# Adaptive-norm layer: gated recurrence, biased attention and product-key expert mixture

A Trainium2 kernel in raw Bass, and a series of changes to it. Each change is traced through the code, then its result is given.

SP streams weight blocks through two `raw` slots, and each block is split into two pieces: ACT rounds a high part into `w_hi`, and DVE or Pool subtracts it into `w_lo`. PE multiplies high and low parts in three matmuls per term and counts finished pieces in `piece_used`, which frees the four piece slots for ACT. Blocks 0 to 33 carry the projections, attention, gated recurrence and output mix, while DVE sums the 48 `ada` tiles into `acc` and PE turns those sums into `gt1`, `mod2` and `gt2_row`. The residual `x1` and the second gate are then spilled to HBM so that the large buffer `W` can reuse their bytes for the expert layer. Explicit semaphores order all engines and DMAs, and `link` and `mark` make DVE wait for its own earlier results.

## The inputs

The reference program's inputs, by name, type and shape:

~~~text
x: float32 [1, 256, 1024]
c: float32 [1, 1024]
w_ada: float32 [1, 1024, 6144]
b_ada: float32 [1, 6144]
w_in: float32 [1, 1024, 5632]
w_branch_a: float32 [1, 512, 1024]
w_branch_b: float32 [1, 512, 1024]
w_out: float32 [1, 1024, 1024]
hgrn_lb: float32 [2, 512]
hgrn_norm_g: float32 [1, 512]
ln1_g: float32 [1, 1024]
ln1_b: float32 [1, 1024]
peer_wq: float32 [1, 1024, 1024]
peer_subkeys: float32 [1, 8, 2, 128, 64]
peer_u: float32 [1, 16384, 1024]
peer_v: float32 [1, 16384, 1024]
ln2_g: float32 [1, 1024]
ln2_b: float32 [1, 1024]
~~~

## The kernel

This version passes the check below. Parts that the changes do not touch are left out, as marked.

~~~python
from contextlib import ExitStack
import concourse.bass as bass
from concourse import mybir
P = 128
F32 = mybir.dt.float32
F32R = mybir.dt.float32r
U32 = mybir.dt.uint32
I32 = mybir.dt.int32
ALU = mybir.AluOpType
ACT = mybir.ActivationFunctionType
AX = mybir.AxisListType.X
T = 256
TT = T // P
D = 1024
KC = D // P
HEADS = 8
DH = 64
HG = 4
CH = 64
NCH = T // CH
NK = 128
PH = 8
TOPK = 16
ALPHA = 2.0 ** 0.25
LN_EPS = 1e-5
RMS_EPS = 1e-6
NEG = -3.0e38
FAR = 1.0e30
HF, HQ, HI, HGATE, QA, KA, VA, GA, GB = 0, 2, 4, 6, 8, 10, 12, 14, 18
BRANCH, WOUT, WQ, NA = 22, 26, 30, 34
NATURAL = set(range(HI, HI + 2)) | set(range(HGATE, HGATE + 2)) | set(range(VA, VA + 2)) | set(range(WOUT, WQ))
DVE_EVAC = set(range(HQ, HQ + 2)) | set(range(HGATE, HGATE + 2)) | set(range(BRANCH, WQ))
NG = NK // 2
G1 = NG // 2
U0 = NA
U2 = U0 + G1 + 1
STEPS = NG - 1 - G1
V2 = U2 + 2 * STEPS
S_RAW, S_PIECE = 2, 4
S_OH = 4
GROUPS = T // 4
ADA_W, ADA_SLOTS = 1024, 4
ADA_TILES = 6 * D // ADA_W * KC
ADA_THIRD = ADA_TILES // 3
def ada_tile(t):
    third, r = divmod(t, ADA_THIRD)
    k, half = (r % KC, r // KC) if third == 0 else divmod(r, 2)
    return third, k, half
def evac_count(b):
    mine = b in DVE_EVAC
    return sum(1 for x in range(b + 1) if (x in DVE_EVAC) == mine)
def ada_at(b):
    first = ADA_THIRD
    out = []
    for x in range(2, 22):
        n = 2 if x < 14 else 1
        if x == b:
            out = list(range(first, first + n))
        first += n
    assert first == ADA_TILES
    return out
def layer(nc, xT_d, x_d, c_d, w_ada_d, b_ada_d, ws_d, lb_d, norm_g_d, ln1_g_d, ln1_b_d, ln1_cols_d,
          keys_d, u_d, v_d, ln2_g_d, ln2_b_d, x1_d, gt2_d, out_d):
    with ExitStack() as ctx:
        base = nc.sbuf_base + (-nc.sbuf_base) % 64
        def sb(name, at, shape, dt=F32):
            return nc.alloc_sbuf_tensor_at(name, [P] + list(shape), dt, offset=base + 4 * at)
        def sem(name):
            return ctx.enter_context(nc.semaphore(name))
# ... lines 70 to 74 left out
        SM, AR = 16384, 17408
        small_at = [SM]
        def small(name, n, dt=F32):
            at = small_at[0]
            small_at[0] += -(-n // 8) * 8
            assert small_at[0] <= AR
            return sb(name, at, [n], dt)
# ... lines 82 to 131 left out
        dist = sb("dist", AR + 17024, [3 * P])
        xT = sb("xT", AR + 17408, [KC, T])
        sig_a = sb("sig_a", AR + 17408, [KC, T])
        sig_b = sb("sig_b", AR + 19456, [KC, T])
        ada = sb("ada", AR + 21504, [ADA_SLOTS, ADA_W])
        acc = sb("acc", AR + 25600, [2, 2 * ADA_W])
        x_nat = sb("x_nat", AR + 21504, [TT, D])
        ln1_g = sb("ln1_g", AR + 23552, [D])
        ln1_b = sb("ln1_b", AR + 24576, [D])
        norm_g = sb("norm_g", AR + 29696, [HG * P])
        scan_m = sb("scan_m", AR + 30208, [HG * T])
        m_hi = sb("m_hi", AR + 30208, [KC, T], F32R)
        m_lo = sb("m_lo", AR + 32256, [KC, T], F32R)
        yaT = sb("yaT", AR + 34304, [HG, T])
        gt1 = sb("gt1", AR + 4096, [D])
        gt2_row = sb("gt2_row", AR + 5120, [D])
        br_a = sb("br_a", AR + 6144, [2 * T])
        br_b = sb("br_b", AR + 6656, [2 * T])
        mix = sb("mix", AR + 7168, [2 * T])
        x1 = sb("x1", AR + 25600, [TT, D])
        h2f = sb("h2f", AR + 20480, [KC, T])
        score = sb("score", AR + 16384, [TT * PH, 2 * NK])
        qpT = sb("qpT", AR + 20480, [PH, T])
        keys = sb("keys", AR + 27648, [PH, 2 * NK])
        R0 = AR + 29696
        s_in = sb("s_in", R0, [2, NK])
# ... lines 158 to 172 left out
        W = sb("W", AR, [NK, T])
# ... lines 174 to 188 left out
        def bank(name):
            return ctx.enter_context(nc.psum_tensor(name, [P, 512], F32))
# ... lines 191 to 241 left out
        def dest(n):
            return raw[:, n % S_RAW].rearrange("p h n -> p (h n)")
        def u_src(g):
            return u_d[bass.ds(g, 1)].rearrange("a p n -> p (a n)")
        def v_src(g):
            return v_d[bass.ds(g, 1)].rearrange("a p n -> p (a n)")
        @block.sync
        def _(sp):
            def raw_free(n):
                sp.wait_ge(hi_ready, 2 * n - 2)
                sp.wait_ge(lo_ready, 2 * n - 2)
            def load_block(n):
                if n >= S_RAW:
                    raw_free(n)
                sp.dma_start(dest(n), ws_d[n]).then_inc(raw_landed[n % S_RAW], 16)
            def load_ada(t):
                third, k, half = ada_tile(t)
                if t >= ADA_SLOTS:
                    sp.wait_ge(ada_done, t - ADA_SLOTS + 1)
                col = third * 2 * ADA_W + half * ADA_W
                sp.dma_start(ada[:, t % ADA_SLOTS], w_ada_d[k * P:(k + 1) * P, col:col + ADA_W]) \
                    .then_inc(ada_landed[t % ADA_SLOTS], 16)
            def load_bias(g):
                sp.wait_ge(acc_cleared, g + 1)
                sp.dma_start(acc[0:1, g % 2], b_ada_d[0:1, g * 2 * ADA_W:(g + 1) * 2 * ADA_W]) \
                    .then_inc(bias_landed[g], 16)
# ... lines 268 to 276 left out
                load_ada(t)
            load_block(0)
            load_block(1)
            load_bias(1)
            sp.dma_start(norm_g[:, :], norm_g_d.partition_broadcast(P)).then_inc(norm_landed, 16)
            for b in range(2, NA):
                for t in ada_at(b):
                    if t == 2 * ADA_THIRD:
                        load_bias(2)
                    load_ada(t)
                load_block(b)
                if b == BRANCH + 2:
                    sp.wait_ge(ada_done, ADA_TILES)
                    sp.dma_start(x_nat[:, :, :], x_d.rearrange("(a p) n -> p a n", p=P)).then_inc(x_landed, 16)
                    sp.dma_start(ln1_g[:, :], ln1_g_d.partition_broadcast(P)).then_inc(x_landed, 16)
                    sp.dma_start(ln1_b[:, :], ln1_b_d.partition_broadcast(P)).then_inc(x_landed, 16)
                    sp.dma_start(ln_cols[:, :], ln1_cols_d).then_inc(x_landed, 16)
                if b == WOUT + 1:
                    sp.wait_ge(keys_cleared, 1)
                    for half in range(2):
                        q = slice(half * DH, (half + 1) * DH)
                        sp.dma_start(keys[q, :, half * NK:(half + 1) * NK], keys_d[q]).then_inc(keys_landed, 16)
            with sp.Fori(0, G1 // 2) as i:
                for e in range(2):
                    raw_free(2 * i + (U0 + e))
                    sp.dma_start(dest(U0 + e), u_src(2 * i + e)).then_inc(raw_landed[(U0 + e) % S_RAW], 16)
            raw_free(U0 + G1)
            sp.dma_start(dest(U0 + G1), u_src(G1)).then_inc(raw_landed[(U0 + G1) % S_RAW], 16)
            with sp.Fori(0, STEPS) as q:
                raw_free(2 * q + U2)
                sp.dma_start(dest(U2), u_src(q + (G1 + 1))).then_inc(raw_landed[U2 % S_RAW], 16)
                raw_free(2 * q + (U2 + 1))
                sp.dma_start(dest(U2 + 1), v_src(q + G1)).then_inc(raw_landed[(U2 + 1) % S_RAW], 16)
            raw_free(V2)
            sp.dma_start(dest(V2), v_src(NG - 1)).then_inc(raw_landed[V2 % S_RAW], 16)
            with sp.Fori(0, G1 // 2) as i:
                for e in range(2):
                    raw_free(2 * i + (V2 + 1 + e))
                    sp.dma_start(dest(V2 + 1 + e), v_src(2 * i + e)).then_inc(raw_landed[(V2 + 1 + e) % S_RAW], 16)
            for t in range(TT):
                sp.wait_ge(z2_ready, t + 1)
# ... lines 318 to 320 left out
        def _(pool):
            n = [0]
            def link(ins):
                n[0] += 1
                ins.then_inc(pool_chain, 1)
                pool.wait_ge(pool_chain, n[0])
            for g in range(2):
                nc.gpsimd.memset(acc[:, g], 0.0).then_inc(acc_cleared, 1)
            nc.gpsimd.memset(ones_pp[:, :], 1.0)
            nc.gpsimd.memset(ones_col[:, :], 1.0).then_inc(consts, 1)
            link(nc.gpsimd.memset(ident[:, :], 0.0))
            nc.gpsimd.affine_select(out=ident[:, :], in_=ident[:, :], compare_op=ALU.not_equal, fill=1.0,
                                    base=0, pattern=[[-1, P]], channel_multiplier=1).then_inc(consts, 1)
            link(nc.gpsimd.iota(dist[:, 0:P].bitcast(I32), pattern=[[-1, P]], base=0, channel_multiplier=1))
            link(nc.gpsimd.iota(dist[:, P:3 * P].bitcast(I32), pattern=[[-1, 2 * P]], base=P, channel_multiplier=1))
# ... lines 336 to 338 left out
            nc.gpsimd.affine_select(out=dist[:, P:3 * P], in_=dist[:, P:3 * P], compare_op=ALU.is_ge, fill=FAR,
                                    base=P, pattern=[[-1, 2 * P]], channel_multiplier=1).then_inc(consts, 1)
            link(nc.gpsimd.iota(iota[:, :].bitcast(I32), pattern=[[1, P]], base=0, channel_multiplier=0))
            nc.gpsimd.tensor_copy(iota[:, :], iota[:, :].bitcast(I32)).then_inc(consts, 1)
            link(nc.gpsimd.memset(scan_m[:, :], 1.0))
            nc.gpsimd.memset(scan_m[:, :].rearrange("p (n c) -> p n c", c=CH)[:, :, 0:1], 0.0).then_inc(consts, 1)
            nc.gpsimd.memset(aT[:, :, :, :], 0.0).then_inc(consts, 1)
            pool.wait_ge(mod1_ready, 1)
            nc.gpsimd.memset(acc[:, 0], 0.0).then_inc(acc_cleared, 1)
            pool.wait_ge(aT_copied, TT)
            nc.gpsimd.affine_select(out=aT[:, :, :, :].rearrange("p a h t -> p (a h) t"),
                                    in_=aT[:, :, :, :].rearrange("p a h t -> p (a h) t"),
                                    compare_op=ALU.is_ge, fill=0.0, base=0,
                                    pattern=[[0, TT * HG], [1, P]], channel_multiplier=-1).then_inc(aT_ready, 1)
            pool.wait_ge(mod2_done, 1)
            pool.wait_ge(gt1_done, 1)
            nc.gpsimd.memset(keys[:, :, :], 0.0).then_inc(keys_cleared, 1)
            pool.wait_ge(gt2_ready, 1)
            pool.dma_start(gt2_d, gt2_row[0:1, :]).then_inc(gt2_spilled, 16)
            pool.wait_ge(x1_ready, TT)
            pool.dma_start(x1_d.rearrange("(a p) n -> p a n", p=P), x1[:, :, :]).then_inc(x1_spilled, 16)
            pool.wait_ge(gt2_spilled, 16)
            pool.wait_ge(x1_spilled, 16)
            pool.wait_ge(lo_ready, 2 * U0 + 2)
            with pool.Fori(0, G1 // 2) as i:
                for n0 in (U0 + 1, U0 + 2):
                    for e in range(2):
                        m0 = (2 * n0 + e) % S_PIECE
                        pool.wait_ge(hi_ready, 4 * i + (2 * n0 + e + 1))
                        nc.gpsimd.nop(nofuse=True)
                        nc.gpsimd.tensor_tensor(w_lo[:, m0], raw[:, n0 % S_RAW, e], w_hi[:, m0].bitcast(F32), ALU.subtract) \
                            .then_inc(lo_ready, 1)
            pool.wait_ge(g_hi_taken, 4)
            start = n[0]
            with pool.Fori(0, GROUPS // S_OH) as i:
                for e in range(S_OH):
                    pool.wait_ge(oh_used, S_OH * i + (e + 1))
                    nc.gpsimd.tensor_copy(j_col[:, 2 * e:2 * e + 2], idx[:, 1, bass.ds(4 * S_OH * i + (4 * e + 2), 2)]).then_inc(pool_chain, 1)
                    pool.wait_ge(pool_chain, S_OH * i + (start + e + 1))
                    nc.gpsimd.nop(nofuse=True)
                    for y in range(2):
                        last = nc.gpsimd.tensor_scalar(oh_j[e][:, 2 + y], iota[:, :], j_col[:, 2 * e + y:2 * e + y + 1], None,
                                                       ALU.is_equal)
                    last.then_inc(ohj_ready, 1)
            pool.wait_ge(piece_used, 2 * V2 + 2)
            pool.dma_start(x1_b[:, :, :], x1_d.rearrange("(a p) n -> p a n", p=P)).then_inc(end_landed, 16)
            pool.dma_start(gt2_b[:, :], gt2_d.rearrange("a n -> (a n)").partition_broadcast(P)).then_inc(end_landed, 16)
# ... lines 386 to 388 left out
        def _(act):
            def copy(out, in_, **kw):
                return nc.scalar.activation(out, in_, ACT.Copy, **kw)
            def split_hi(n, landed, slot_block):
                s = slot_block % S_RAW
                act.wait_ge(raw_landed[s], landed)
                for e in range(2):
                    m = 2 * n + e
                    if not isinstance(m, int) or m >= S_PIECE:
                        act.wait_ge(piece_used, m - S_PIECE + 1)
                    copy(w_hi[:, (2 * slot_block + e) % S_PIECE], raw[:, s, e]).then_inc(hi_ready, 1)
# ... lines 400 to 403 left out
            for b in range(NA):
# ... lines 405 to 450 left out
                if b == 16:
                    for t, src in enumerate((px[3], pv[0])):
                        act.wait_ge(aT_done, t + 1)
                        if t == 0:
                            act.wait_ge(consts, 6)
                        for c in range(2):
                            q = slice(c * CH, (c + 1) * CH)
                            last = copy(aT[q, t, :, c * CH:(c + 1) * CH],
                                        src[q, :].rearrange("p (h t) -> p h t", h=HG)[:, :, c * CH:(c + 1) * CH])
                        last.then_inc(aT_copied, 1)
                if b == 17:
                    for t, src in enumerate((pv[1], px[3])):
                        act.wait_ge(kl_done, t + 1)
                        copy(kl_nat[:, t], src[:, :].rearrange("p (h t) -> p h t", h=HG)).then_inc(kl_ready, 1)
                if b == 21:
                    for t, src in enumerate((px[3], pv[0])):
                        act.wait_ge(o_done, t + 1)
                        copy(o_nat[:, t], src[:, :]).then_inc(o_copied, 1)
                    act.wait_ge(ss_ready, 1)
                    nc.scalar.activation(rms[:, :], sumsq[:, :], ACT.Sqrt).then_inc(rms_ready, 1)
                h = b - 15
                if 0 <= h < HEADS:
                    act.wait_ge(s_max, h + 1)
                    x = h % 2
                    for t, q in enumerate((slice(0, P), slice(P, 3 * P))):
                        last = nc.scalar.activation(prob[:, x, q], prob[:, x, q], ACT.Exp,
# ... lines 477 to 479 left out
                h = b - 16
                if 0 <= h < HEADS:
                    act.wait_ge(pT_done, h + 1)
                    if h >= 1:
                        act.wait_ge(pv_done, h)
                    copy(pT[:, :], px[1][:, 0:3 * P]).then_inc(pT_ready, 1)
                for h in range(1, HEADS, 2):
                    if b == min(h + 17, 23):
                        act.wait_ge(pv_done, h + 1)
                        copy(yaT[:, h // 2], px[2][:, 0:T]).then_inc(ya_copied, 1)
                if b == 23:
                    act.wait_ge(ya_copied, HEADS // 2)
                    copy(a_hi[:, 0:4], yaT[:, :, :]).then_inc(act_hi, 1)
                    for t, src in enumerate((pv[1], px[3])):
# ... lines 494 to 504 left out
                if e == WOUT + 1:
                    act.wait_ge(consts, 1)
                    nc.scalar.activation(warm[:, :], ones_col[:, :], ACT.Sqrt)
                if e == WOUT + 3:
                    act.wait_ge(var_ready, 1)
                    nc.scalar.activation(std[:, :], std[:, :], ACT.Sqrt).then_inc(std_ready, 1)
                    act.wait_ge(mod2_ln_ready, 1)
                    act.wait_ge(x1T_done, 1)
# ... lines 513 to 529 left out
                for t in range(TT):
                    act.wait_ge(score_done, 2 * c + t + 1)
                    copy(score[:, t * PH + 2 * c:t * PH + 2 * c + 2],
                         px[(2 * c + t) % 4][:, :].rearrange("p (h n) -> p h n", h=2)).then_inc(score_copied, 1)
            act.wait_ge(score_copied, PH)
            act.wait_ge(gt2_spilled, 16)
            def load_scores(i):
                copy(s_in[:, :, :].rearrange("p a n -> p (a n)"),
                     score[:, bass.ds(i, 1)].rearrange("p a n -> p (a n)")).then_inc(s_in_ready, 1)
            def gelu_pair(i, e):
                act.wait_ge(piece_used, 4 * i + (2 * (U0 + e) + 2))
                nc.scalar.activation(W[:, bass.ds(4 * i + 2 * e, 2)],
                                     pw[e][:, :].rearrange("p (j t) -> p j t", j=2), ACT.Gelu).then_inc(u_taken, 1)
# ... lines 543 to 554 left out
                gelu_pair(G1 // 2 - 1, e)
            act.wait_ge(best_ready, 1)
            nc.scalar.activation(gate[:, :, :], gate[:, :, :], ACT.Exp).then_inc(gate_exp, 1)
            for a in range(2):
                act.wait_ge(idxT_done, 1)
                copy(idx[:, a], px[2][:, a * T:(a + 1) * T]).then_inc(g_hi_taken, S_OH // 2)
            act.wait_ge(x1_spilled, 16)
            act.wait_ge(g_hi_taken, S_OH)
            def one_hot_j(i, e):
                k = e % S_OH
                act.wait_ge(oh_used, S_OH * i + (e + 1))
                for y in range(2):
                    last = nc.scalar.activation(oh_j[k][:, y], iota[:, :], ACT.Abs, scale=-1.0,
                                                bias=idx[:, 1, bass.ds(4 * S_OH * i + (4 * e + y), 1)])
                last.then_inc(act_chain, 1)
                act.wait_ge(act_chain, S_OH * i + (e + 2))
                nc.scalar.activation(oh_j[k][:, 0:2], oh_j[k][:, 0:2], ACT.Relu, scale=-1.0, bias=ones_col[:, :]) \
                    .then_inc(ohj_act_ready, 1)
            def take_upper(i, e):
                act.wait_ge(oh_used, S_OH * i + (S_OH + e + 1))
                copy(W[:, 2 * G1:NK, bass.ds(4 * S_OH * i + 4 * e, 4)],
                     pg[e][:, :].rearrange("p (t j) -> p j t", t=4)[:, 2 * G1:NK]).then_inc(g_hi_taken, 1)
# ... lines 577 to 586 left out
            def gelu(q):
                nc.scalar.activation(gel[:, :], pw[0][:, :], ACT.Gelu).then_inc(u_taken, 1)
            def split_w(q, pair, used, e):
                act.wait_ge(piece_used, used + e)
                copy(ws_hi[:, e], W[:, bass.ds(2 * pair + e, 1)].rearrange("p a t -> p (a t)")).then_inc(wsplit_hi, 1)
# ... lines 592 to 616 left out
        def _(pe):
            def three(out, pairs, start=True, stop=True):
                for x, (lh, ll, rh, rl) in enumerate(pairs):
                    nc.tensor.matmul(out, lh, rh, start=start and x == 0, stop=False)
                    nc.tensor.matmul(out, lh, rl, start=False, stop=False)
                    last = nc.tensor.matmul(out, ll, rh, start=False, stop=stop and x == len(pairs) - 1)
                return last
            def weights(m):
                s = m % S_PIECE
                return w_hi[:, s], w_lo[:, s]
# ... lines 627 to 641 left out
            def rows_piece(b, h, x_hi, x_lo):
                hi, lo = (w.rearrange("p (k c) -> p k c", k=KC // 2) for w in weights(2 * b + h))
                for t, bk in enumerate((pw[b % 2], pv[b % 2])):
                    q = slice(t * P, (t + 1) * P)
                    last = three(bk[:, 0:256],
                                 [(x_hi[:, 4 * h + k, q], x_lo[:, 4 * h + k, q], hi[:, k], lo[:, k])
                                  for k in range(KC // 2)], start=h == 0, stop=h == 1)
                last.then_inc(piece_used, 1)
# ... lines 650 to 656 left out
            def after(b):
# ... lines 658 to 701 left out
                if 0 <= h < HEADS:
                    pe.wait_ge(act_took, evac_count(KA + 1))
                    if h >= 1:
                        pe.wait_ge(s_max, h)
                    r = slice((h % 2) * DH, (h % 2 + 1) * DH)
                    nc.tensor.matmul(px[0][:, 0:P], qT[r, h // 2, 0:P], kT[r, h // 2, 0:P], start=True, stop=True)
                    nc.tensor.matmul(px[0][:, P:3 * P], qT[r, h // 2, P:T], kT[r, h // 2, :], start=True, stop=True) \
                        .then_inc(s_done, 1)
                def transposes(h):
                    pe.wait_ge(p_ready, h + 1)
                    if h >= 1:
                        pe.wait_ge(pT_ready, h)
                    for x in range(3):
                        last = nc.tensor.transpose(px[1][:, x * P:(x + 1) * P], prob[:, h % 2, x * P:(x + 1) * P], ident[:, :])
                    last.then_inc(pT_done, 1)
                def values(h):
                    pe.wait_ge(pT_ready, h + 1)
                    pe.wait_ge(act_took, evac_count(VA + 1))
                    if h >= 2 and h % 2 == 0:
                        pe.wait_ge(ya_copied, h // 2)
                    o, v = slice((h % 2) * DH, (h % 2 + 1) * DH), slice(h * DH, (h + 1) * DH)
                    nc.tensor.matmul(px[2][o, 0:T], va[:, 0, v], pT[:, 0:T], start=True, stop=False)
                    nc.tensor.matmul(px[2][o, P:T], va[:, 1, v], pT[:, T:3 * P], start=False, stop=True).then_inc(pv_done, 1)
                if 0 <= b - 14 < HEADS:
                    transposes(b - 14)
                if 0 <= b - 15 < HEADS - 1:
                    values(b - 15)
                if b == 21:
                    pe.wait_ge(yb_ready, 1)
                    for t, dst in enumerate((pv[1], px[3])):
                        for c in range(HG):
                            last = nc.tensor.transpose(dst[:, c * P:(c + 1) * P], o_nat[:, t, c * P:(c + 1) * P], ident[:, :])
                        last.then_inc(ybT_done, 1)
                    values(HEADS - 1)
                if b == 22:
                    pe.wait_ge(ada_done, ADA_TILES)
                    pe.wait_ge(pT_ready, HEADS)
                    for half in range(2):
                        last = nc.tensor.matmul(px[half][:, :], ones_pp[:, :], acc[:, 1, half * 512:(half + 1) * 512],
                                                start=True, stop=True)
                    last.then_inc(gt1_done, 1)
                if b == 23:
                    pe.wait_ge(ya_copied, HEADS // 2)
                    for c in range(KC):
                        nc.tensor.matmul(px[2][:, c:c + 1], acc[:, 1, ADA_W + c * P:ADA_W + (c + 1) * P],
                                         ones_col[:, :], start=True, stop=True)
                    for c in range(KC):
                        last = nc.tensor.matmul(px[2][:, KC + c:KC + c + 1], acc[:, 0, c * P:(c + 1) * P],
                                                ones_col[:, :], start=True, stop=True)
                    last.then_inc(mod2_done, 1)
                if b == 24:
                    pe.wait_ge(gt1_ready, 1)
                    for half in range(2):
                        last = nc.tensor.matmul(px[half][0:1, :], ones_col[:, :],
                                                acc[:, 0, ADA_W + half * 512:ADA_W + (half + 1) * 512], start=True, stop=True)
                    last.then_inc(gt2_done, 1)
            for b in range(NA):
                for h in range(2):
                    m = 2 * b + h
                    pe.wait_ge(lo_ready, m + 1)
                    if h == 0 and b >= 2:
                        pe.wait_ge(dve_took if b - 2 in DVE_EVAC else act_took, evac_count(b - 2))
                    if b < BRANCH and b not in NATURAL:
                        columns_piece(m, pw[b % 2][:, h * T:(h + 1) * T], halves=0 if m == 0 else None)
# ... lines 766 to 800 left out
            def u_pair(n, n0, bk):
                for e in range(2):
                    pe.wait_ge(lo_ready, 2 * n + (e + 1))
                    columns_piece(2 * n0 + e, bk[:, e * T:(e + 1) * T])
# ... lines 805 to 843 left out
            def step(q, first=False):
                pe.wait_ge(u_taken, q + (G1 + 3))
                u_pair(2 * q + U2, U2, pw[0])
                v_pair(2 * q + (U2 + 1), U2 + 1, 2 * q, first=first)
# ... lines 848 to 858 left out
        def _(dve):
            v = nc.vector
            def layer_norm_stats(z, tiles):
                for t in tiles:
                    for half in range(2):
                        i = (2 * t + half) * 6
                        last = v.bn_stats(bn[:, i:i + 6], z[:, t, half * 512:(half + 1) * 512])
                    link(last)
                    link(v.bn_aggr(mv[:, 2 * t:2 * t + 2], bn[:, 12 * t:12 * t + 12]))
            def layer_norm_apply(z, t, g, b):
                link(v.reciprocal(rstd[:, t:t + 1], std[:, t:t + 1]))
                link(v.tensor_scalar(z, z, mv[:, 2 * t:2 * t + 1], rstd[:, t:t + 1], ALU.subtract, ALU.mult))
                link(v.tensor_tensor(z, z, g[:, :], ALU.mult))
                return v.tensor_tensor(z, z, b[:, :], ALU.add)
            chain = {"n": 0, "at": None}
            def link(ins):
                chain["n"] += 1
                ins.then_inc(dve_chain, 1)
                dve.wait_ge(dve_chain, chain["n"] if chain["at"] is None else chain["at"] + chain["n"])
            def mark(ins, s, value):
                ins.then_inc(s, 1)
                dve.wait_ge(s, value)
            def split_lo_piece(n, n0, e):
                m0 = (2 * n0 + e) % S_PIECE
                dve.wait_ge(hi_ready, 2 * n + (e + 1))
                v.tensor_tensor(w_lo[:, m0], raw[:, n0 % S_RAW, e], w_hi[:, m0].bitcast(F32), ALU.subtract).then_inc(lo_ready, 1)
            def split_lo(n, n0):
                for e in range(2):
                    split_lo_piece(n, n0, e)
            def sum_ada(t):
                third, k, half = ada_tile(t)
                if t % ADA_THIRD == 0:
                    dve.wait_ge(bias_landed[third], 16)
                dve.wait_ge(ada_landed[t % ADA_SLOTS], 16 * (t // ADA_SLOTS + 1))
                back = 1 if third == 0 else 2
                if t >= back:
                    dve.wait_ge(ada_done, t - back + 1)
                a = acc[:, third % 2, half * ADA_W:(half + 1) * ADA_W]
                v.scalar_tensor_tensor(a, ada[:, t % ADA_SLOTS], sc_col[:, k:k + 1], a, ALU.mult, ALU.add).then_inc(ada_done, 1)
            dve.wait_ge(small_landed, 32)
            link(v.tensor_tensor(lb_max[:, :], lb_raw[:, 0:HG], lb_raw[:, HG:2 * HG], ALU.max))
# ... lines 900 to 920 left out
            def act_split_lo(src, stage):
                for half in range(2):
                    q = slice(half * KC // 2, (half + 1) * KC // 2)
                    dve.wait_ge(act_hi, stage + half + 1)
                    v.tensor_tensor(a_lo[:, q], src[:, q], a_hi[:, q].bitcast(F32), ALU.subtract).then_inc(act_lo, 1)
            for b in range(NA):
                if b >= 2:
                    split_lo(b, b)
                if b == 1:
                    act_split_lo(xT, 0)
                e = b - 2
                s = e % 2
                if HQ <= e < HQ + 2:
                    r = slice((e - HQ) * 512, (e - HQ + 1) * 512)
# ... lines 935 to 937 left out
                    r = e - HGATE
                    dve.wait_ge(sig_done, r + 3)
                    for t, src in enumerate((pw[s], pv[s])):
                        d = sgh[:, t, r * 256:(r + 1) * 256]
                        last = v.tensor_tensor(d, src[:, 0:256], d, ALU.mult)
                    last.then_inc(dve_took, 1)
                h = b - 15
                if 0 <= h < HEADS:
                    x = h % 2
                    dve.wait_ge(s_done, h + 1)
                    if h == 0:
                        dve.wait_ge(consts, 3)
                    if h >= 2:
                        dve.wait_ge(pT_done, h - 1)
                    link(v.scalar_tensor_tensor(prob[:, x], dist[:, :], -(2.0 ** (-8.0 * (h + 1) / HEADS)), px[0][:, 0:3 * P],
                                                ALU.mult, ALU.add))
                    v.reduce_max(rmax[:, 2 * x:2 * x + 1], prob[:, x, 0:P], AX)
                    link(v.reduce_max(rmax[:, 2 * x + 1:2 * x + 2], prob[:, x, P:3 * P], AX))
                    mark(v.tensor_scalar(rmax[:, 2 * x:2 * x + 2], rmax[:, 2 * x:2 * x + 2], -1.0, None, ALU.mult), s_max, h + 1)
                if b == 4:
                    dve.wait_ge(act_took, evac_count(HF + 1))
                    for c in range(HG):
                        q = slice(c * T, (c + 1) * T)
                        last = v.tensor_scalar(lf[:, q], lf[:, q], om_lb[:, c:c + 1], lb_col[:, c:c + 1], ALU.mult, ALU.add)
                    link(last)
                    v.tensor_scalar(kh[:, :], lf[:, :], -1.0, 1.0, ALU.mult, ALU.add).then_inc(f_ready, 1)
                if b == 10:
                    dve.wait_ge(lf_ready, 1)
                    dve.wait_ge(consts, 5)
                    link(v.tensor_tensor_scan(bcum[:, :], scan_m[:, :], lf[:, :], 0.0, ALU.mult, ALU.add))
                    bc = bcum[:, :].rearrange("p (n c) -> p n c", c=CH)
                    full = [P, HG * NCH, CH]
                    v.tensor_tensor(q_e[:, :].rearrange("p (n c) -> p n c", c=CH), bc,
                                    bc[:, :, CH // 2:CH // 2 + 1].broadcast_to(full), ALU.subtract).then_inc(d_ready, 1)
                    v.tensor_tensor(k_l[:, :].rearrange("p (n c) -> p n c", c=CH),
                                    bc[:, :, CH - 1:CH].broadcast_to(full), bc, ALU.subtract).then_inc(d_ready, 1)
                if b == 12:
                    dve.wait_ge(e_ready, 1)
# ... lines 976 to 991 left out
                if b == 21:
                    sq = qh[:, :].rearrange("p (a n) -> p a n", a=TT)
                    for t in range(TT):
                        dve.wait_ge(o_copied, t + 1)
                        last = v.tensor_tensor(sq[:, t], o_nat[:, t], o_nat[:, t], ALU.mult)
                    link(last)
                    link(v.tensor_reduce(sumsq[:, :], qh[:, :].rearrange("p (g d) -> p g d", d=P), AX, ALU.add))
                    v.tensor_scalar(sumsq[:, :], sumsq[:, :], 1.0 / P, RMS_EPS, ALU.mult, ALU.add).then_inc(ss_ready, 1)
                    dve.wait_ge(rms_ready, 1)
                    link(v.reciprocal(rms_i[:, :], rms[:, :]))
                    dve.wait_ge(norm_landed, 16)
                    ov = o_nat[:, :, :].rearrange("p a (h d) -> p (a h) d", d=P)
                    link(v.tensor_tensor(ov, ov, rms_i[:, :].unsqueeze(2).broadcast_to([P, TT * HG, P]), ALU.mult))
                    link(v.tensor_tensor(o_nat[:, :, :], o_nat[:, :, :], norm_g[:, :].unsqueeze(1).broadcast_to([P, TT, HG * P]), ALU.mult))
                    v.tensor_tensor(o_nat[:, :, :], o_nat[:, :, :], sgh[:, :, :], ALU.mult).then_inc(yb_ready, 1)
                h = b - 15
                if 0 <= h < HEADS:
                    x = h % 2
                    dve.wait_ge(p_exp, h + 1)
                    link(v.reciprocal(rinv[:, 2 * x:2 * x + 2], rsum[:, 2 * x:2 * x + 2]))
                    v.tensor_scalar(prob[:, x, 0:P], prob[:, x, 0:P], rinv[:, 2 * x:2 * x + 1], None, ALU.mult)
                    v.tensor_scalar(prob[:, x, P:3 * P], prob[:, x, P:3 * P], rinv[:, 2 * x + 1:2 * x + 2], None,
                                    ALU.mult).then_inc(p_ready, 1)
                for t in ada_at(b):
                    sum_ada(t)
                if b == 23:
                    dve.wait_ge(act_hi, 3)
                    v.tensor_tensor(a_lo[:, 0:4], yaT[:, :, :], a_hi[:, 0:4].bitcast(F32), ALU.subtract).then_inc(act_lo, 1)
                    dve.wait_ge(act_hi, 4)
                    for t, src in enumerate((pv[1], px[3])):
# ... lines 1022 to 1025 left out
                if BRANCH <= e < BRANCH + 4:
# ... lines 1027 to 1030 left out
                    if r >= 1:
                        dve.wait_ge(m_hi_ready, r)
                    v.tensor_tensor(br_a[:, :], pw[s][:, :], sig_a[:, q].rearrange("p c t -> p (c t)"), ALU.mult)
                    ins = v.tensor_tensor(br_b[:, :], pv[s][:, :], sig_b[:, q].rearrange("p c t -> p (c t)"), ALU.mult)
                    mark(ins, dve_took, evac_count(e))
                    mark(v.tensor_tensor(mix[:, :], br_a[:, :], br_b[:, :], ALU.add), mix_ready, r + 1)
                    dve.wait_ge(m_hi_ready, r + 1)
                    mark(v.tensor_tensor(m_lo[:, q].rearrange("p c t -> p (c t)"), mix[:, :],
                                         m_hi[:, q].rearrange("p c t -> p (c t)").bitcast(F32), ALU.subtract), m_lo_ready, r + 1)
                if b == 25:
                    dve.wait_ge(gt1_done, 1)
                    v.tensor_copy(gt1[:, 0:512], px[0][:, :])
                    v.tensor_copy(gt1[:, 512:1024], px[1][:, :]).then_inc(gt1_ready, 1)
                if b == 26:
                    dve.wait_ge(mod2_done, 1)
                    v.tensor_copy(mod2[:, 0:KC], px[2][:, 0:KC])
                    link(v.tensor_scalar(mod2[:, KC:2 * KC], px[2][:, KC:2 * KC], 1.0, None, ALU.add))
                if b == 27:
                    dve.wait_ge(gt2_done, 1)
                    for half in range(2):
                        last = v.tensor_copy(gt2_row[0:1, half * 512:(half + 1) * 512], px[half][0:1, :])
                    last.then_inc(gt2_ready, 1)
                if WOUT <= e < WQ:
                    r = e - WOUT
                    q = slice(r * 256, (r + 1) * 256)
                    dve.wait_ge(piece_used, 2 * e + 2)
                    if r == 0:
                        dve.wait_ge(x_landed, 64)
                    for t, src in enumerate((pw[s], pv[s])):
                        last = v.tensor_tensor(x1[:, t, q], src[:, 0:256], gt1[:, q], ALU.mult)
                    mark(last, dve_took, evac_count(e))
                    for t in range(TT):
                        last = v.scalar_tensor_tensor(x1[:, t, q], x_nat[:, t, q], ALPHA, x1[:, t, q], ALU.mult, ALU.add)
                    link(last)
                    for t in range(TT):
                        last = v.bn_stats(bn[:, (4 * t + r) * 6:(4 * t + r + 1) * 6], x1[:, t, q])
                    if r == 0:
                        link(v.tensor_tensor(sb_cols[:, :], ln_cols[:, 0:KC], mod2[:, KC:2 * KC], ALU.mult))
                        v.tensor_tensor(mod2[:, 0:KC], mod2[:, 0:KC], sb_cols[:, :], ALU.add)
                        v.tensor_tensor(mod2[:, KC:2 * KC], mod2[:, KC:2 * KC], ln_cols[:, KC:2 * KC], ALU.mult).then_inc(mod2_ln_ready, 1)
                    if r == 3:
                        link(last)
                        for t in range(TT):
                            last = v.bn_aggr(mv[:, 2 * t:2 * t + 2], bn[:, 24 * t:24 * t + 24])
                        link(last)
                        v.tensor_scalar(std[:, :], mv[:, :].rearrange("p (t x) -> p t x", x=2)[:, :, 1], LN_EPS, None,
                                        ALU.add).then_inc(var_ready, 1)
                        dve.wait_ge(std_ready, 1)
                        link(v.reciprocal(rstd[:, :], std[:, :]))
# ... lines 1080 to 1089 left out
                if b >= NA - TT:
                    t = b - (NA - TT)
                    link(v.tensor_tensor(x1[:, t], x1[:, t], ln1_g[:, :], ALU.mult))
                    v.tensor_tensor(x1[:, t], x1[:, t], ln1_b[:, :], ALU.add).then_inc(x1_ready, 1)
            split_lo(U0, U0)
            iota16 = iota[:, 0:TOPK]
            def go(ins):
                chain["n"] += 1
                ins.then_inc(dve_chain, 1)
                return chain["n"]
            def need(c, alone=False):
                dve.wait_ge(dve_chain, chain["at"] + c)
                if alone:
                    v.nop(nofuse=True)
# ... lines 1104 to 1169 left out
            def one_hot_i(i, e):
                dve.wait_ge(oh_used, S_OH * i + (e + 1))
                for y in range(4):
                    t = 4 * S_OH * i + (4 * e + y)
                    last = v.tensor_scalar(oh_i[e % S_OH][:, y], iota[:, :], idx[:, 0, bass.ds(t, 1)],
                                           idx[:, 2, bass.ds(t, 1)], ALU.is_equal, ALU.mult)
                last.then_inc(ohi_ready, 1)
            def take_lower(i, e):
                dve.wait_ge(g_hi_taken, S_OH * i + (S_OH + e + 1))
                w = W[:, 0:2 * G1, bass.ds(4 * S_OH * i + 4 * e, 4)]
                v.tensor_tensor(w, pg[e][:, :].rearrange("p (t j) -> p j t", t=4)[:, 0:2 * G1], w, ALU.mult) \
                    .then_inc(g_lo_taken, 1)
# ... lines 1182 to 1191 left out
            def product(q):
                dve.wait_ge(u_taken, q + (G1 + 3))
                w = W[:, bass.ds(2 * q + 2 * G1, 2)].rearrange("p a t -> p (a t)")
                v.tensor_tensor(w, w, gel[:, :], ALU.mult).then_inc(prod_ready, 1)
            def w_lo_part(pair, split, e):
                dve.wait_ge(wsplit_hi, split + (e + 1))
                v.tensor_tensor(ws_lo[:, e], W[:, bass.ds(2 * pair + e, 1)].rearrange("p a t -> p (a t)"),
                                ws_hi[:, e].bitcast(F32), ALU.subtract).then_inc(wsplit_lo, 1)
# ... lines 1200 to 1232 left out
def kernel(**inputs):
# ... lines 1234 to 1237 left out
    def columns(w):
        n = w.shape[1] // 256
        return w.reshape(KC, P, n, 2, P).transpose(2, 1, 3, 0, 4).reshape(n, P, 2048)
    def rows(w):
        n = w.shape[1] // 256
        return w.reshape(KC, P, n, 256).transpose(2, 1, 0, 3).reshape(n, P, 2048)
# ... lines 1244 to 1262 left out
    args = [nc.dram_tensor(k, x.shape, mybir.dt.from_np(x.dtype), kind="ExternalInput").ap() for k, x in arrays.items()]
    args.append(nc.dram_tensor("x1_spill", (T, D), F32).ap())
    args.append(nc.dram_tensor("gate2_spill", (1, D), F32).ap())
    args.append(nc.dram_tensor("out_0", (T, D), F32, kind="ExternalOutput").ap())
# ... lines 1267 to 1270 left out
~~~

## The check

Each version is built for the chip and then run in the instruction-level simulator with its race detector on. The run must end, and the outputs must be finite and agree with the reference within bounds. A version can fail by a data race (a PSUM bank conflict among them), a semaphore race, a deadlock, NaN or inf, wrong values, a read of memory that it has not written, or a refusal by the build. The simulator fills memory that was never written with NaN and refuses most reads of bytes that still belong to an earlier tile.

## Change 1, to the kernel above

~~~diff
--- before.py
+++ after.py
@@ -38,6 +38,7 @@
 V2 = U2 + 2 * STEPS
 S_RAW, S_PIECE = 2, 4
 S_OH = 4
+POOL_LO = range(4, 24)
 GROUPS = T // 4
 ADA_W, ADA_SLOTS = 1024, 4
 ADA_TILES = 6 * D // ADA_W * KC
@@ -52,8 +53,8 @@
 def ada_at(b):
     first = ADA_THIRD
     out = []
-    for x in range(2, 22):
-        n = 2 if x < 14 else 1
+    for x in range(2, BRANCH + 3):
+        n = 0 if x == 21 else 2 if x % 2 == 0 and x < 22 else 1
         if x == b:
             out = list(range(first, first + n))
         first += n
@@ -345,11 +346,18 @@
             nc.gpsimd.memset(aT[:, :, :, :], 0.0).then_inc(consts, 1)
             pool.wait_ge(mod1_ready, 1)
             nc.gpsimd.memset(acc[:, 0], 0.0).then_inc(acc_cleared, 1)
-            pool.wait_ge(aT_copied, TT)
-            nc.gpsimd.affine_select(out=aT[:, :, :, :].rearrange("p a h t -> p (a h) t"),
-                                    in_=aT[:, :, :, :].rearrange("p a h t -> p (a h) t"),
-                                    compare_op=ALU.is_ge, fill=0.0, base=0,
-                                    pattern=[[0, TT * HG], [1, P]], channel_multiplier=-1).then_inc(aT_ready, 1)
+            for b in POOL_LO:
+                m0 = (2 * b + 1) % S_PIECE
+                pool.wait_ge(lo_ready, 2 * b + 1)
+                pool.wait_ge(hi_ready, 2 * b + 2)
+                nc.gpsimd.tensor_tensor(w_lo[:, m0], raw[:, b % S_RAW, 1], w_hi[:, m0].bitcast(F32), ALU.subtract) \
+                    .then_inc(lo_ready, 1)
+                if b == 16:
+                    pool.wait_ge(aT_copied, TT)
+                    nc.gpsimd.affine_select(out=aT[:, :, :, :].rearrange("p a h t -> p (a h) t"),
+                                            in_=aT[:, :, :, :].rearrange("p a h t -> p (a h) t"),
+                                            compare_op=ALU.is_ge, fill=0.0, base=0,
+                                            pattern=[[0, TT * HG], [1, P]], channel_multiplier=-1).then_inc(aT_ready, 1)
             pool.wait_ge(mod2_done, 1)
             pool.wait_ge(gt1_done, 1)
             nc.gpsimd.memset(keys[:, :, :], 0.0).then_inc(keys_cleared, 1)
@@ -466,8 +474,6 @@
                     for t, src in enumerate((px[3], pv[0])):
                         act.wait_ge(o_done, t + 1)
                         copy(o_nat[:, t], src[:, :]).then_inc(o_copied, 1)
-                    act.wait_ge(ss_ready, 1)
-                    nc.scalar.activation(rms[:, :], sumsq[:, :], ACT.Sqrt).then_inc(rms_ready, 1)
                 h = b - 15
                 if 0 <= h < HEADS:
                     act.wait_ge(s_max, h + 1)
@@ -483,6 +489,9 @@
                     if h >= 1:
                         act.wait_ge(pv_done, h)
                     copy(pT[:, :], px[1][:, 0:3 * P]).then_inc(pT_ready, 1)
+                if b == 21:
+                    act.wait_ge(ss_ready, 1)
+                    nc.scalar.activation(rms[:, :], sumsq[:, :], ACT.Sqrt).then_inc(rms_ready, 1)
                 for h in range(1, HEADS, 2):
                     if b == min(h + 17, 23):
                         act.wait_ge(pv_done, h + 1)
@@ -1037,19 +1046,10 @@
                     dve.wait_ge(m_hi_ready, r + 1)
                     mark(v.tensor_tensor(m_lo[:, q].rearrange("p c t -> p (c t)"), mix[:, :],
                                          m_hi[:, q].rearrange("p c t -> p (c t)").bitcast(F32), ALU.subtract), m_lo_ready, r + 1)
-                if b == 25:
+                if b == WOUT + 1:
                     dve.wait_ge(gt1_done, 1)
                     v.tensor_copy(gt1[:, 0:512], px[0][:, :])
-                    v.tensor_copy(gt1[:, 512:1024], px[1][:, :]).then_inc(gt1_ready, 1)
-                if b == 26:
-                    dve.wait_ge(mod2_done, 1)
-                    v.tensor_copy(mod2[:, 0:KC], px[2][:, 0:KC])
-                    link(v.tensor_scalar(mod2[:, KC:2 * KC], px[2][:, KC:2 * KC], 1.0, None, ALU.add))
-                if b == 27:
-                    dve.wait_ge(gt2_done, 1)
-                    for half in range(2):
-                        last = v.tensor_copy(gt2_row[0:1, half * 512:(half + 1) * 512], px[half][0:1, :])
-                    last.then_inc(gt2_ready, 1)
+                    mark(v.tensor_copy(gt1[:, 512:1024], px[1][:, :]), gt1_ready, 1)
                 if WOUT <= e < WQ:
                     r = e - WOUT
                     q = slice(r * 256, (r + 1) * 256)
@@ -1064,10 +1064,18 @@
                     link(last)
                     for t in range(TT):
                         last = v.bn_stats(bn[:, (4 * t + r) * 6:(4 * t + r + 1) * 6], x1[:, t, q])
-                    if r == 0:
+                    if r == 1:
+                        dve.wait_ge(mod2_done, 1)
+                        v.tensor_copy(mod2[:, 0:KC], px[2][:, 0:KC])
+                        link(v.tensor_scalar(mod2[:, KC:2 * KC], px[2][:, KC:2 * KC], 1.0, None, ALU.add))
                         link(v.tensor_tensor(sb_cols[:, :], ln_cols[:, 0:KC], mod2[:, KC:2 * KC], ALU.mult))
                         v.tensor_tensor(mod2[:, 0:KC], mod2[:, 0:KC], sb_cols[:, :], ALU.add)
                         v.tensor_tensor(mod2[:, KC:2 * KC], mod2[:, KC:2 * KC], ln_cols[:, KC:2 * KC], ALU.mult).then_inc(mod2_ln_ready, 1)
+                    if r == 2:
+                        dve.wait_ge(gt2_done, 1)
+                        for half in range(2):
+                            ins = v.tensor_copy(gt2_row[0:1, half * 512:(half + 1) * 512], px[half][0:1, :])
+                        ins.then_inc(gt2_ready, 1)
                     if r == 3:
                         link(last)
                         for t in range(TT):
~~~

This change has Pool subtract the odd `w_lo` piece of blocks 4 to 23, respaces the `ada` tiles, and moves DVE's `gt1`, `mod2` and `gt2_row` copies later. Two things are to be checked: whether each `w_lo` piece is written and counted in `lo_ready` exactly once across `split_lo` and Pool, and whether `gt1_ready` can be reached while PE waits for it at `b == 24`.

In DVE's loop `split_lo(b, b)` still runs for every `b >= 2`, and it calls `split_lo_piece` for `e` 0 and 1. At block 4 DVE subtracts pieces 8 and 9 into `w_lo` slots 0 and 1, its ninth and tenth `lo_ready` increments. Pool's loop starts at the same block, where `m0 = (2 * b + 1) % S_PIECE` is 1, so it writes slot 1 too. Pool waits for `lo_ready` >= 9 and `hi_ready` >= 10. Nine increments cover DVE's pieces 0 to 8, and DVE's piece 9 starts on the same `hi_ready` >= 10. Neither write of slot 1 waits for the other: a data race. The block also adds three to `lo_ready`, so PE's later waits pass a piece or more early.

`gt1_ready` is now raised in DVE's block 27, while PE waits for it at `b == 24` with at most 50 pieces used. ACT's piece 54 waits for `piece_used` >= 51, and DVE's `split_lo(27, 27)` waits for `hi_ready` >= 55. That circle is a second fault, but block 4 is met twenty blocks before it.

Verdict: it fails with a data race.

Result: the version failed with a data race.

~~~text
RaceCondition: Single-core race (core 0)
WRITE(w_lo_51) without proper synchronization with prior op WRITE(w_lo_51) which is DVE instruction #48, but this WRITE is only synchronized with DVE instructions through #47.
Prior Instruction I-4256 : DVE TensorTensor wait:S[hi_ready]>=10 out=[dt.float32r@w_lo_51_set+1024:[[4096, 128], [1, 1024]]] in=[dt.float32@raw_49_set+1024:[[4096, 128], [1, 1024]], dt.float32@w_hi_50_set+1024:[[4096, 128], [1, 1024]]] op=AluOpType.subtract  update:S[lo_ready]++1
Current Instruction I-531 :  PL TensorTensor wait:S[hi_ready]>=10 out=[dt.float32r@w_lo_51_set+1024:[[4096, 128], [1, 1024]]] in=[dt.float32@raw_49_set+1024:[[4096, 128], [1, 1024]], dt.float32@w_hi_50_set+1024:[[4096, 128], [1, 1024]]] op=AluOpType.subtract  update:S[lo_ready]++1
~~~

## Change 2, to the kernel above

This one passes the check and is taken as given; later changes start from it.

~~~diff
--- before.py
+++ after.py
@@ -52,8 +52,8 @@
 def ada_at(b):
     first = ADA_THIRD
     out = []
-    for x in range(2, 22):
-        n = 2 if x < 14 else 1
+    for x in range(2, BRANCH + 3):
+        n = 2 if x < 11 else 1
         if x == b:
             out = list(range(first, first + n))
         first += n
@@ -148,7 +148,7 @@
         br_a = sb("br_a", AR + 6144, [2 * T])
         br_b = sb("br_b", AR + 6656, [2 * T])
         mix = sb("mix", AR + 7168, [2 * T])
-        x1 = sb("x1", AR + 25600, [TT, D])
+        x1 = sb("x1", AR + 8192, [TT, D])
         h2f = sb("h2f", AR + 20480, [KC, T])
         score = sb("score", AR + 16384, [TT * PH, 2 * NK])
         qpT = sb("qpT", AR + 20480, [PH, T])
@@ -533,6 +533,7 @@
                          px[(2 * c + t) % 4][:, :].rearrange("p (h n) -> p h n", h=2)).then_inc(score_copied, 1)
             act.wait_ge(score_copied, PH)
             act.wait_ge(gt2_spilled, 16)
+            act.wait_ge(x1_spilled, 16)
             def load_scores(i):
                 copy(s_in[:, :, :].rearrange("p a n -> p (a n)"),
                      score[:, bass.ds(i, 1)].rearrange("p a n -> p (a n)")).then_inc(s_in_ready, 1)
@@ -558,7 +559,6 @@
             for a in range(2):
                 act.wait_ge(idxT_done, 1)
                 copy(idx[:, a], px[2][:, a * T:(a + 1) * T]).then_inc(g_hi_taken, S_OH // 2)
-            act.wait_ge(x1_spilled, 16)
             act.wait_ge(g_hi_taken, S_OH)
             def one_hot_j(i, e):
                 k = e % S_OH
@@ -733,14 +733,14 @@
                             last = nc.tensor.transpose(dst[:, c * P:(c + 1) * P], o_nat[:, t, c * P:(c + 1) * P], ident[:, :])
                         last.then_inc(ybT_done, 1)
                     values(HEADS - 1)
-                if b == 22:
+                if b == WOUT - 1:
                     pe.wait_ge(ada_done, ADA_TILES)
                     pe.wait_ge(pT_ready, HEADS)
                     for half in range(2):
                         last = nc.tensor.matmul(px[half][:, :], ones_pp[:, :], acc[:, 1, half * 512:(half + 1) * 512],
                                                 start=True, stop=True)
                     last.then_inc(gt1_done, 1)
-                if b == 23:
+                if b == WOUT:
                     pe.wait_ge(ya_copied, HEADS // 2)
                     for c in range(KC):
                         nc.tensor.matmul(px[2][:, c:c + 1], acc[:, 1, ADA_W + c * P:ADA_W + (c + 1) * P],
@@ -749,7 +749,7 @@
                         last = nc.tensor.matmul(px[2][:, KC + c:KC + c + 1], acc[:, 0, c * P:(c + 1) * P],
                                                 ones_col[:, :], start=True, stop=True)
                     last.then_inc(mod2_done, 1)
-                if b == 24:
+                if b == WOUT + 1:
                     pe.wait_ge(gt1_ready, 1)
                     for half in range(2):
                         last = nc.tensor.matmul(px[half][0:1, :], ones_col[:, :],
@@ -1037,19 +1037,10 @@
                     dve.wait_ge(m_hi_ready, r + 1)
                     mark(v.tensor_tensor(m_lo[:, q].rearrange("p c t -> p (c t)"), mix[:, :],
                                          m_hi[:, q].rearrange("p c t -> p (c t)").bitcast(F32), ALU.subtract), m_lo_ready, r + 1)
-                if b == 25:
+                if b == WOUT + 1:
                     dve.wait_ge(gt1_done, 1)
                     v.tensor_copy(gt1[:, 0:512], px[0][:, :])
-                    v.tensor_copy(gt1[:, 512:1024], px[1][:, :]).then_inc(gt1_ready, 1)
-                if b == 26:
-                    dve.wait_ge(mod2_done, 1)
-                    v.tensor_copy(mod2[:, 0:KC], px[2][:, 0:KC])
-                    link(v.tensor_scalar(mod2[:, KC:2 * KC], px[2][:, KC:2 * KC], 1.0, None, ALU.add))
-                if b == 27:
-                    dve.wait_ge(gt2_done, 1)
-                    for half in range(2):
-                        last = v.tensor_copy(gt2_row[0:1, half * 512:(half + 1) * 512], px[half][0:1, :])
-                    last.then_inc(gt2_ready, 1)
+                    mark(v.tensor_copy(gt1[:, 512:1024], px[1][:, :]), gt1_ready, 1)
                 if WOUT <= e < WQ:
                     r = e - WOUT
                     q = slice(r * 256, (r + 1) * 256)
@@ -1064,10 +1055,18 @@
                     link(last)
                     for t in range(TT):
                         last = v.bn_stats(bn[:, (4 * t + r) * 6:(4 * t + r + 1) * 6], x1[:, t, q])
-                    if r == 0:
+                    if r == 1:
+                        dve.wait_ge(mod2_done, 1)
+                        v.tensor_copy(mod2[:, 0:KC], px[2][:, 0:KC])
+                        link(v.tensor_scalar(mod2[:, KC:2 * KC], px[2][:, KC:2 * KC], 1.0, None, ALU.add))
                         link(v.tensor_tensor(sb_cols[:, :], ln_cols[:, 0:KC], mod2[:, KC:2 * KC], ALU.mult))
                         v.tensor_tensor(mod2[:, 0:KC], mod2[:, 0:KC], sb_cols[:, :], ALU.add)
                         v.tensor_tensor(mod2[:, KC:2 * KC], mod2[:, KC:2 * KC], ln_cols[:, KC:2 * KC], ALU.mult).then_inc(mod2_ln_ready, 1)
+                    if r == 2:
+                        dve.wait_ge(gt2_done, 1)
+                        for half in range(2):
+                            ins = v.tensor_copy(gt2_row[0:1, half * 512:(half + 1) * 512], px[half][0:1, :])
+                        ins.then_inc(gt2_ready, 1)
                     if r == 3:
                         link(last)
                         for t in range(TT):
~~~

## Change 3, on top of change 2

~~~diff
--- before.py
+++ after.py
@@ -285,13 +285,13 @@
                         load_bias(2)
                     load_ada(t)
                 load_block(b)
-                if b == BRANCH + 2:
+                if b == WOUT:
                     sp.wait_ge(ada_done, ADA_TILES)
                     sp.dma_start(x_nat[:, :, :], x_d.rearrange("(a p) n -> p a n", p=P)).then_inc(x_landed, 16)
                     sp.dma_start(ln1_g[:, :], ln1_g_d.partition_broadcast(P)).then_inc(x_landed, 16)
                     sp.dma_start(ln1_b[:, :], ln1_b_d.partition_broadcast(P)).then_inc(x_landed, 16)
                     sp.dma_start(ln_cols[:, :], ln1_cols_d).then_inc(x_landed, 16)
-                if b == WOUT + 1:
+                if b == WQ:
                     sp.wait_ge(keys_cleared, 1)
                     for half in range(2):
                         q = slice(half * DH, (half + 1) * DH)
@@ -1040,7 +1040,7 @@
                 if b == WOUT + 1:
                     dve.wait_ge(gt1_done, 1)
                     v.tensor_copy(gt1[:, 0:512], px[0][:, :])
-                    mark(v.tensor_copy(gt1[:, 512:1024], px[1][:, :]), gt1_ready, 1)
+                    v.tensor_copy(gt1[:, 512:1024], px[1][:, :]).then_inc(gt1_ready, 1)
                 if WOUT <= e < WQ:
                     r = e - WOUT
                     q = slice(r * 256, (r + 1) * 256)
~~~

This change issues the `x_nat`, `ln1_g`, `ln1_b`, `ln_cols` and `keys` loads at later blocks and drops DVE's own wait on `gt1_ready`. Two things are to be checked: whether `x_landed` and `keys_landed` are still reached without stalling the block loads for good, and whether DVE's copies into `gt1` are complete before its multiply into `x1` at `e == WOUT` reads them.

SP issues block 26's load, then waits for `ada_done` >= 48. In the version it starts from the last tile belongs to block 24, which DVE sums without needing a later load. Four DMAs of 16 then give the 64 that DVE awaits at `e == WOUT`. For `keys`, SP waits after block 30's load; Pool raises `keys_cleared` after `gt1_done` and `mod2_done`, from PE's blocks 25 and 26, whose loads are long issued. Neither wait stalls for good.

DVE copies `px[0]` and `px[1]` into `gt1` in block 27. Its last wait on itself before that is the `mark` of `m_lo_ready` >= 4. In block 28 it waits for `hi_ready` >= 58, `piece_used` >= 54 and `x_landed` >= 64. The 54th piece closes block 26, while PE consults `gt1_ready` only at block 27, so none of these counts stands behind the copies. The multiply reads `gt1[:, 0:256]` with the first copy's write unordered: a data race. The Trainium skill's VectorE page measured that one intervening op removes such a stale read; three ops intervene here, but the check still requires a wait.

Verdict: it fails with a data race.

Result: the version failed with a data race.

~~~text
RaceCondition: Single-core race (core 0)
READ(gt1_118) without proper synchronization with prior op WRITE(gt1_118) which is DVE instruction #230, but this READ is only synchronized with DVE instructions through #229.
Prior Instruction I-4595 : DVE TensorCopy wait:S[gt1_done]>=1 out=[dt.float32@gt1_118_set:[[1024, 128], [1, 512]]] in=[dt.float32@px0_set:[[512, 128], [1, 512]]] 
Current Instruction I-4603 : DVE TensorTensor wait:S[x_landed]>=64 out=[dt.float32@x1_123_set:[[2048, 128], [1, 256]]] in=[dt.float32@pw0_set:[[512, 128], [1, 256]], dt.float32@gt1_118_set:[[1024, 128], [1, 256]]] op=AluOpType.mult 
~~~

## Change 4, on top of change 2

~~~diff
--- before.py
+++ after.py
@@ -52,8 +52,8 @@
 def ada_at(b):
     first = ADA_THIRD
     out = []
-    for x in range(2, BRANCH + 3):
-        n = 2 if x < 11 else 1
+    for x in range(2, 22):
+        n = 2 if x < 14 else 1
         if x == b:
             out = list(range(first, first + n))
         first += n
@@ -285,13 +285,13 @@
                         load_bias(2)
                     load_ada(t)
                 load_block(b)
-                if b == BRANCH + 2:
+                if b == WOUT:
                     sp.wait_ge(ada_done, ADA_TILES)
                     sp.dma_start(x_nat[:, :, :], x_d.rearrange("(a p) n -> p a n", p=P)).then_inc(x_landed, 16)
                     sp.dma_start(ln1_g[:, :], ln1_g_d.partition_broadcast(P)).then_inc(x_landed, 16)
                     sp.dma_start(ln1_b[:, :], ln1_b_d.partition_broadcast(P)).then_inc(x_landed, 16)
                     sp.dma_start(ln_cols[:, :], ln1_cols_d).then_inc(x_landed, 16)
-                if b == WOUT + 1:
+                if b == WQ:
                     sp.wait_ge(keys_cleared, 1)
                     for half in range(2):
                         q = slice(half * DH, (half + 1) * DH)
@@ -533,7 +533,6 @@
                          px[(2 * c + t) % 4][:, :].rearrange("p (h n) -> p h n", h=2)).then_inc(score_copied, 1)
             act.wait_ge(score_copied, PH)
             act.wait_ge(gt2_spilled, 16)
-            act.wait_ge(x1_spilled, 16)
             def load_scores(i):
                 copy(s_in[:, :, :].rearrange("p a n -> p (a n)"),
                      score[:, bass.ds(i, 1)].rearrange("p a n -> p (a n)")).then_inc(s_in_ready, 1)
@@ -733,14 +732,14 @@
                             last = nc.tensor.transpose(dst[:, c * P:(c + 1) * P], o_nat[:, t, c * P:(c + 1) * P], ident[:, :])
                         last.then_inc(ybT_done, 1)
                     values(HEADS - 1)
-                if b == WOUT - 1:
+                if b == 22:
                     pe.wait_ge(ada_done, ADA_TILES)
                     pe.wait_ge(pT_ready, HEADS)
                     for half in range(2):
                         last = nc.tensor.matmul(px[half][:, :], ones_pp[:, :], acc[:, 1, half * 512:(half + 1) * 512],
                                                 start=True, stop=True)
                     last.then_inc(gt1_done, 1)
-                if b == WOUT:
+                if b == 23:
                     pe.wait_ge(ya_copied, HEADS // 2)
                     for c in range(KC):
                         nc.tensor.matmul(px[2][:, c:c + 1], acc[:, 1, ADA_W + c * P:ADA_W + (c + 1) * P],
~~~

This change restores the earlier `ada_at` schedule and PE positions for `gt1` and `mod2`, delays the `x_nat` and `keys` loads, and removes ACT's wait on `x1_spilled`. Two things are to be checked: whether every `gelu_pair` write to `W` over `x1` is ordered after the `x1` spill, and whether `px[0]`, `px[1]` and `px[2]` keep their sums until DVE copies them.

`x1` lies on rows 32 to 39 of `W`, and `gelu_pair(i, e)` writes rows `4 * i + 2 * e` and the next, so it first touches `x1` at `i` = 8. Its wait is then `piece_used` >= 4 * 8 + 2 * 34 + 2 = 102, PE's block 50. For that block `u_pair` waits for `lo_ready` >= 101 and 102. DVE's blocks 0 to 34 supply 70, and blocks 35 to 66 are subtracted by Pool's loop, which stands after `pool.wait_ge(x1_spilled, 16)`. Each Gelu write on `x1` thus follows the spill through Pool, PE and `piece_used`.

PE writes `px[0]` and `px[1]` at block 22, after `pT_ready` >= 8 has emptied the head work. Its `gt2` matmuls into them wait at block 27 for `gt1_ready`, raised by DVE's second copy. `px[2]` is filled at block 23 after `ya_copied` >= 4 and copied by DVE in block 29. DVE copies the `gt2` sums in block 30. PE next writes all three banks with its transposes of `x1` at block 30, which wait for `xn_ready`, raised in DVE's block 31 after these copies, and the scores come later still. All three banks keep their sums until read.

Verdict: it passes the check.

Result: the version passed the check.
